# A change to a kernel

A Trainium2 kernel in raw Bass. Each change is traced through the code before it is run; then its result is given, and at the end why.

## The inputs

From the reference program:

~~~python
D_MODEL = 1024
BATCH = 1
SEQ = 256
DEPTH = 2
N_META = 16
DN_HEADS = 4
DN_DK = 128
DN_DV = 128
DN_CONV = 5
DN_CHUNK = 64
DIFF_HEADS = 4
DIFF_D = 64
DIFF_DV = 2 * DIFF_D
MLA_HEADS = 4
MLA_NOPE = 128
MLA_ROPE = 64
MLA_DV = 128
MLA_Q_RANK = 256
MLA_KV_RANK = 128
ROPE_THETA = 10000.0
T5_BUCKETS = 32
T5_MAX_DIST = 128
Q_BLOCK = 128
D_MIX = DN_HEADS * DN_DV + DIFF_HEADS * DIFF_DV + MLA_HEADS * MLA_DV
IN_SPLITS = (
    DN_HEADS * DN_DK,
    DN_HEADS * DN_DK,
    DN_HEADS * DN_DV,
    DN_HEADS * DN_DV,
    2 * DN_HEADS,
    2 * DN_HEADS,
    2 * DIFF_HEADS * DIFF_D,
    2 * DIFF_HEADS * DIFF_D,
    DIFF_HEADS * DIFF_DV,
    MLA_Q_RANK,
    MLA_KV_RANK,
    MLA_ROPE,
)
IN_COLS = 2 * DN_HEADS * DN_DK + 2 * DN_HEADS * DN_DV + 4 * DN_HEADS + 4 * DIFF_HEADS * DIFF_D + DIFF_HEADS * DIFF_DV + MLA_Q_RANK + MLA_KV_RANK + MLA_ROPE
D_FF = 2816
N_EXPERTS = 8
TOP_K = 2
D_FF_EXPERT = 3584
RMS_EPS = 1e-6
~~~

The reference program's inputs, by name, type and shape:

~~~text
x: float32 [1, 256, 1024]
meta_tokens: float32 [16, 1024]
rel_bias_table: float32 [32, 4]
attn_norm_w: float32 [2, 1024]
w_in: float32 [2, 1024, 4048]
dn_conv_w: float32 [2, 5, 1536]
dn_a_log: float32 [2, 2, 4]
dn_dt_bias: float32 [2, 2, 4]
dn_norm_w: float32 [2, 128]
diff_q_norm_w: float32 [2, 64]
diff_k_norm_w: float32 [2, 64]
diff_lambda: float32 [2, 4, 64]
diff_subln_w: float32 [2, 128]
mla_q_lat_norm_w: float32 [2, 256]
mla_w_uq: float32 [2, 256, 768]
mla_kv_lat_norm_w: float32 [2, 128]
mla_w_ukv: float32 [2, 128, 1024]
mla_q_norm_w: float32 [2, 192]
mla_k_norm_w: float32 [2, 192]
w_out: float32 [2, 1536, 1024]
ffn_norm_w: float32 [2, 1024]
ffn_w_gate: float32 [1, 1024, 2816]
ffn_w_up: float32 [1, 1024, 2816]
ffn_w_down: float32 [1, 2816, 1024]
router_w: float32 [1, 1024, 8]
moe_w_gate: float32 [1, 8, 1024, 3584]
moe_w_up: float32 [1, 8, 1024, 3584]
moe_w_down: float32 [1, 8, 3584, 1024]
~~~

## The kernel

This version passes the check below. Parts that the changes do not touch are left out, as marked.

~~~python
import math
from contextlib import ExitStack
import numpy as np
import concourse.bass as bass
from concourse import mybir
F32 = mybir.dt.float32
F32R = mybir.dt.float32r
ALU = mybir.AluOpType
ACT = mybir.ActivationFunctionType
AX = mybir.AxisListType
P = 128
D = 1024
KT = D // P
# ... lines 14 to 21 left out
MR = 64
# ... lines 23 to 28 left out
NEXP = 8
# ... lines 30 to 35 left out
SKEW = 184
SKEW_W = SKEW + T
C_ATT, C_FFN, C_CONV, C_DNN, C_SUB = 0, 8, 16, 76, 77
C_QL, C_KL, C_MQ, C_MQR, C_MK, C_MKR = 78, 80, 81, 82, 83, 84
C_DQ, C_DK, C_AL, C_DT, C_LAM = 85, 86, 87, 88, 89
NPAR = 93
M_ID, M_ONE, M_B64, M_B16, M_TRI, M_TRIM = 0, 1, 2, 3, 4, 6
M_LV = 7
NMAT = M_LV + 2 * LEVELS
# ... lines 45 to 51 stand in the diff
def shape_constants():
    j, i = np.meshgrid(np.arange(P), np.arange(P), indexing="ij")
    mats = np.zeros((P, NMAT, P), np.float32)
    mats[:, M_ID] = j == i
    mats[:, M_ONE] = 1
    mats[:, M_B64] = j // 64 == i // 64
    mats[:, M_B16] = j // META == i // META
    mats[:, M_TRI] = j <= i
    mats[:, M_TRI + 1] = j >= i
# ... lines 61 to 66 left out
    half = MR // 2
    inv = (np.float32(1) / (np.float32(10000) ** (np.arange(half, dtype=np.float32) / np.float32(half)))).astype(np.float32)
# ... lines 69 to 73 left out
    for c in range(half):
        turn[c + half, c] = -1
        turn[c, c + half] = 1
# ... lines 77 to 89 left out
    iota = np.broadcast_to(np.arange(P, dtype=np.float32), (P, P)).copy()
    return {"c_mats": mats, "c_rot": rot, "c_turn": turn, "c_small": small, "c_onehot": onehot, "c_iota": iota}
# ... lines 92 to 111 left out
class Steps:
    def __init__(self, sem, names):
        self.sem, self.names, self.turn = sem, {n: i + 1 for i, n in enumerate(names)}, -1
# ... lines 115 to 117 left out
    def mark(self, inst, *name):
        assert self.order[self.n] == name, (self.order[self.n], name)
        self.n += 1
        inst.then_inc(self.sem, 1)
    def wait(self, eng, layer, *name):
        eng.wait_ge(self.sem, layer * len(self.order) + self.names[name])
class Chain:
    def __init__(self, eng, sem):
        self.eng, self.sem, self.n = eng, sem, 0
    def __call__(self, inst):
        self.n += 1
        inst.then_inc(self.sem, 1)
        self.eng.wait_ge(self.sem, self.n)
def dn_orders():
    pe, act, dve = [], [], []
    act += [("e_beta",), ("e_abs",), ("softplus",), ("e_alog",)]
    dve += [("abs",), ("gates",), ("gate_cols",), ("meta_kqv",)]
# ... lines 135 to 203 left out
def program(nc, a, out):
    ctx = ExitStack()
    with ctx:
        def sem(name):
            return ctx.enter_context(nc.semaphore(name))
# ... lines 209 to 228 left out
        iota = sb("iota", [P, P])
# ... lines 230 to 241 left out
            def put(name, shape, dt=F32):
                size = (int(np.prod(shape[1:])) * 4 + 31) // 32 * 32
                t = nc.alloc_sbuf_tensor_at(name, list(shape), dt, offset=where[0])
                where[0] += size
                assert where[0] <= nc.sbuf_usable_end, (name, where[0])
                return t
            return put, where
        put, mark = region(work)
# ... lines 250 to 268 left out
        put, mark = region(y_at)
        cin = put("cin", [P, 2, 2, T + 4])
        cacc = put("cacc", [P, 2, 2, T])
        u32a = put("u32a", [P, KT, T])
        assert mark[0] <= mixer_end
        put, mark = region(u_at)
# ... lines 275 to 278 left out
        put, mark = region(split_at)
# ... lines 280 to 282 left out
        put, mark = region(y_at)
# ... lines 284 to 291 left out
        put, mark = region(y_at)
# ... lines 293 to 295 left out
        put, mark = region(split_at)
# ... lines 297 to 301 left out
        put, mark = region(qkv_at)
# ... lines 303 to 305 left out
        put, mark = region(u_at)
# ... lines 307 to 311 left out
        put, mark = region(work)
# ... lines 313 to 316 left out
        put, mark = region(work)
# ... lines 318 to 321 left out
        u32_at = (nc.sbuf_usable_end - KT * T * 4) // 64 * 64
        assert mark[0] <= u32_at
        u32 = nc.alloc_sbuf_tensor_at("u32", [P, KT, T], F32, offset=u32_at)
        put, mark = region(work)
        x_hi = put("x_hi", [P, 2, D], F32R)
        x_lo = put("x_lo", [P, 2, D], F32R)
        acc = put("acc", [P, 2, D])
        xe_hi = put("xe_hi", [P, KT, P], F32R)
        xe_lo = put("xe_lo", [P, KT, P], F32R)
        sel = put("sel", [P, 2, P], F32R)
        sel_t = put("sel_t", [P, 2, P], F32R)
        eg = put("eg", [P, 512])
        eh = put("eh", [P, 512])
        et_hi = put("et_hi", [P, 4, P], F32R)
        et_lo = put("et_lo", [P, 4, P], F32R)
        ye_hi = put("ye_hi", [P, D], F32R)
        ye_f = put("ye_f", [P, D])
# ... lines 339 to 345 stand in the diff
        ps = ctx.enter_context(nc.psum_tensor("ps", [P, 8, 512], F32))
        scratch = nc.dram_tensor("bias_rows", (H, P, 544), F32, kind="Internal").ap()
        consts_in = sem("consts_in")
        h_in = sem("h_in")
        bias_sent, bias_in = sem("bias_sent"), sem("bias_in")
        mla_w_in = sem("mla_w_in")
        router_in = sem("router_in")
        out_sent = sem("out_sent")
        raw_full = [sem(f"raw_full{i}") for i in range(RAW_SLOTS)]
        hi_ready, lo_ready, half_used = sem("hi_ready"), sem("lo_ready"), sem("half_used")
        evac = {"act": sem("evacuated_act"), "dve": sem("evacuated_dve")}
        conv_done, conv_act = sem("conv_done"), sem("conv_act")
        pads_done = sem("pads_done")
        squares_ready, squares_used = sem("squares_ready"), sem("squares_used")
        stat_filled, log_taken, rstd_ready, rstd_used = (sem(x) for x in ("stat_filled", "log_taken", "rstd_ready", "rstd_used"))
        u32_ready, uhi_ready, ulo_ready = sem("u32_ready"), sem("uhi_ready"), sem("ulo_ready")
        hid_ready = sem("hid_ready")
        dve_chain, act_chain = sem("dve_chain"), sem("act_chain")
        init_pe, init_dve = sem("init_pe"), sem("init_dve")
        dn_pe, dn_act, dn_dve = (Steps(sem(f"dn_{e}"), o) for e, o in zip(("pe", "act", "dve"), dn_orders()))
        df, ml = [], []
        for l in range(DEPTH):
            o = attention_orders(len(QUERIES[l]), [("lam",)], [("lam",)], [("lam_p",), ("lam",)])
            df.append([Steps(sem(f"df{l}_{e}"), x) for e, x in zip(("pe", "act", "dve"), o)])
            prods = [(k, hh) for k in ("qn", "qr", "kn") for hh in range(H)] + [("v", t) for t in range(3)]
            o = attention_orders(
                len(QUERIES[l]),
                [("proj",) + x for x in prods] + [("kturn",)] + [("qturn", hh) for hh in range(H)],
                [("proj",) + x for x in prods],
                [("kr_w",), ("kr",)] + [("qrot", hh) for hh in range(H)])
            ml.append([Steps(sem(f"ml{l}_{e}"), x) for e, x in zip(("pe", "act", "dve"), o)])
        fr_pe = Steps(sem("fr_pe"), [("logits",)] + [("u", q) for q in range(4)] + [("h", q) for q in range(4)] + [("rank",)])
        fr_act = Steps(sem("fr_act"), [("u", q) for q in range(4)] + [("h", q) for q in range(4)] + [("gate_exp",)])
# ... lines 379 to 385 stand in the diff
            "sel_t_ready", "ye_f_ready", "ye_hi_ready", "ye_ready", "scattered", "acc_added"))
        mat = lambda n: mats[:, n, :]
        ident = mat(M_ID)
        ones = mat(M_ONE)
        bc = lambda ap, axis, n: ap.unsqueeze(axis).to_broadcast(
            list(ap.shape[:axis]) + [n] + list(ap.shape[axis:]))
        heads = lambda ap: ap.rearrange("p (h n) -> p h n", h=H)
        def level_cols(x, n, odd, hh=None):
            size = 1 << n
            flat = x[:, :, :].rearrange("p h n -> p (h n)") if hh is None else x[:, hh, :]
# ... lines 396 to 405 left out
        for l in range(DEPTH):
# ... lines 407 to 409 left out
            for c0 in list(range(0, 2048, 256)) + [COL_CQ]:
                ph["in"].append(group("act", [unit(KT, 256, (0, cols_of(c0, 256)))]))
            ph["in"].append(group("act", [unit(
                KT, 256, (0, cols_of(COL_KV, P)), (P, cols_of(COL_KR, MR)),
                (P + 64, cols_of(COL_BA, 32)), (P + 96, cols_of(COL_BA + 8, 32)))]))
            for c0 in range(COL_DF, COL_CQ, 256):
                ph["in"].append(group("act", [unit(KT, 256, (0, cols_of(c0, 256)))]))
# ... lines 417 to 420 left out
            if l == 0:
                for g in range(11):
                    for kind, consumer in (("gate", "act"), ("up", "dve")):
                        src = a[f"ffn_w_{kind}"][0, :, 256 * g:256 * g + 256].rearrange("(k p) n -> p k n", p=P)
                        ph[kind].append(group(consumer, [unit(KT, 256, (0, src))]))
                for g in range(4):
                    mem = []
                    for k0, nk in ((0, 8), (8, 7), (15, 7)):
                        src = a["ffn_w_down"][0, k0 * P:(k0 + nk) * P, 256 * g:256 * g + 256].rearrange("(k p) n -> p k n", p=P)
                        mem.append(unit(nk, 256, (0, src)))
                    ph["down"].append(group("dve", mem))
            plan.append(ph)
        NU = len(units)
# ... lines 434 to 440 left out
        def half(u, i):
# ... lines 442 to 445 left out
        def w_view(tiles, u, i):
            n, _, nk, r = half(u, i)
            return tiles[n % SPLITS][:, 0:r.shape[1]].rearrange("p (k n) -> p k n", k=nk)
        EU = 42
        NPASS = 2
        mslot = lambda k: (NU + k) % RAW_SLOTS
        block = ctx.enter_context(nc.Block())
        def moe_stream(sp):
            def load(n, slot, dst_k, src):
                sp.wait_ge(lo_ready, 2 * (n - RAW_SLOTS + 1))
                v = raw[:, slot, :].rearrange("p (k n) -> p k n", k=dst_k)
                sp.dma_start(v, src).then_inc(raw_full[slot], 16)
            def wide(w, e, c, half):
                v = a[w][0].rearrange("e (k p) (c n) -> e c p k n", p=P, n=512)
                return v[e, c, :, 4 * half:4 * half + 4, :]
            def tall(e, c, half):
                v = a["moe_w_down"][0].rearrange("e (c k p) n -> e c p k n", p=P, k=4)
                return v[e, c, :, 2 * half:2 * half + 2, :]
            def experts(pas):
                with sp.Fori(0, NEXP) as e:
                    base = NU + (pas * NEXP + e) * EU
                    k = 0
                    for w in ("moe_w_gate", "moe_w_up"):
                        for half in range(2):
                            load(base + k, mslot(k), 4, wide(w, e, 0, half))
                            k += 1
                    with sp.Fori(1, 7) as c:
                        for j in range(6):
                            n = base + 4 + (c - 1) * 6 + j
                            if j < 4:
                                load(n, mslot(4 + j), 4, wide(("moe_w_gate", "moe_w_up")[j // 2], e, c, j % 2))
                            else:
                                load(n, mslot(4 + j), 2, tall(e, c - 1, j % 2))
                    for j in range(2):
                        load(base + 40 + j, mslot(40 + j), 2, tall(e, 6, j))
# ... lines 481 to 485 left out
        def _(sp):
            for u, (nk, width, pieces) in enumerate(units):
# ... lines 488 to 490 left out
                for c0, src in pieces:
                    sp.dma_start(v[:, :, c0:c0 + src.shape[2]], src).then_inc(raw_full[u % RAW_SLOTS], 16)
            moe_stream(sp)
            sp.wait_ge(moe_done, 1)
            sp.dma_start(out[0].rearrange("(t p) n -> p t n", p=P), acc[:, :, :]).then_inc(out_sent, 16)
            sp.wait_ge(out_sent, 16)
        @block.gpsimd
        def _(pool):
            for dst, src in ((mats[:, :, :], a["c_mats"]), (rot[:, :, :], a["c_rot"]), (turn[:, :], a["c_turn"]),
# ... lines 500 to 502 left out
                pool.dma_start(dst, src).then_inc(consts_in, 16)
# ... lines 504 to 517 left out
        def _(act):
# ... lines 519 to 521 left out
            def hi_upto(u):
                while split[0] <= min(u, NU - 1):
                    n = split[0]
                    act.wait_ge(raw_full[n % RAW_SLOTS], raw_target[n])
                    for i in range(2):
                        q, _, _, r = half(n, i)
                        if q >= SPLITS:
                            act.wait_ge(half_used, q - SPLITS + 1)
                        nc.scalar.activation(w_hi[q % SPLITS][:, 0:r.shape[1]], r, ACT.Copy).then_inc(hi_ready, 1)
# ... lines 531 to 543 left out
            def hi_of_u(c0, src):
                for k in range(KT):
                    n_u[0] += 1
                    act.wait_ge(u32_ready, n_u[0])
                    nc.scalar.activation(u_hi[:, k, c0:T], src[:, k, c0:T], ACT.Copy).then_inc(uhi_ready, 1)
# ... lines 549 to 553 left out
            for l in range(DEPTH):
# ... lines 555 to 560 left out
                for j, g in enumerate(plan[l]["in"]):
                    u = groups[g][1][-1]
                    hi_upto(min(u + 1, groups[plan[l]["in"][-1]][1][-1]))
                    act.wait_ge(half_used, 2 * u + 2)
# ... lines 565 to 584 left out
                    else:
                        hf = 256 * (j - 14)
# ... lines 587 to 646 left out
                for name, i in S.order[1:]:
# ... lines 648 to 655 left out
                    else:
# ... lines 657 to 659 left out
                        for t, (_, m) in enumerate(KEYS):
                            fin = nc.scalar.activation(pts[0:m, i % 2, t, c0:T], ps[0:m, 4 + t, c0:T], ACT.Copy)
# ... lines 662 to 666 left out
                for k, (_, what, i) in enumerate(S.order[:15]):
                    pe_s.wait(act, 0, "proj", what, i)
                    if what == "v":
                        m = KEYS[i][1]
                        inst = nc.scalar.activation(mv[0:m, i, :], ps[0:m, k % 4, :], ACT.Copy)
                    else:
                        dst = {"qn": mqn, "qr": mqr, "kn": mkn}[what]
                        m = MR if what == "qr" else P
                        inst = nc.scalar.activation(dst[0:m, i, :], ps[0:m, k % 4, 0:T], ACT.Copy)
# ... lines 676 to 679 left out
                for name, i in S.order[15:]:
# ... lines 681 to 688 left out
                    else:
# ... lines 690 to 692 left out
                        for t, (_, m) in enumerate(KEYS):
                            fin = nc.scalar.activation(pts[0:m, i % 2, t, c0:T], ps[0:m, 4 + t, c0:T], ACT.Copy)
# ... lines 695 to 700 left out
                if l == 0:
                    hi_of_u(c0, u32)
                    for j, g in enumerate(plan[l]["gate"]):
                        u = groups[g][1][0]
                        hi_upto(u + 1)
                        act.wait_ge(half_used, 2 * u + 2)
# ... lines 707 to 711 left out
            S = fr_act
            S.begin(0)
            for q in range(8):
                what, t, hf = "uh"[q // 4], q // 2 % 2, q % 2
                fr_pe.wait(act, 0, what, q % 4)
                dst = (x_hi if what == "u" else acc)[:, t, 512 * hf:512 * hf + 512]
                S.mark(nc.scalar.activation(dst, ps[:, FRONT[q % 4], :], ACT.Copy), what, q % 4)
            fr_dve.wait(act, 0, "top")
            S.mark(nc.scalar.activation(rcol[:, 4:6], rcol[:, 4:6], ACT.Exp), "gate_exp")
            def hi(q0, j, m):
                slot = mslot(j // 2)
                if j % 2 == 0:
                    act.wait_ge(raw_full[slot], arrived[slot] + 16 * (m + 1))
                act.wait_ge(half_used, q0 + j - SPLITS + 1)
                nc.scalar.activation(w_hi[(2 * NU + j) % SPLITS][:, :], raw[:, slot, PART * (j % 2):PART * (j % 2) + PART],
                                     ACT.Copy).then_inc(hi_ready, 1)
            def silu(item, c, q_gate):
                act.wait_ge(half_used, q_gate + 1)
                act.wait_ge(eh_ready, 7 * item + c + 1)
                nc.scalar.activation(eg[:, :], ps[:, 0, :], ACT.Silu).then_inc(silu_done, 1)
            def et_high(item, c, q_down):
# ... lines 733 to 767 stand in the diff
                experts(1)
        @block.vector
        def _(dve):
            V = nc.vector
            link = Chain(dve, dve_chain)
            split = [0]
            pieces = []
            jobs = [0]
            applied = [0]
            ulo = [0]
            def lo_upto(u):
                while split[0] <= min(u, NU - 1):
                    n = split[0]
                    for i in range(2):
                        q, _, _, r = half(n, i)
                        dve.wait_ge(hi_ready, q + 1)
                        V.tensor_tensor(w_lo[q % SPLITS][:, 0:r.shape[1]], r, w_hi[q % SPLITS][:, 0:r.shape[1]].bitcast(F32),
                                        ALU.subtract).then_inc(lo_ready, 1)
# ... lines 786 to 810 left out
            def model_norm(l, col, c0, dst):
                cs = slice(c0, T)
                squares(*[h[:, k, cs] for k in range(KT)])
                r = factor(cs)
                for k in range(KT):
# ... lines 816 to 818 left out
            def model_low(c0, src):
                for k in range(KT):
                    ulo[0] += 1
                    dve.wait_ge(uhi_ready, ulo[0])
                    i = V.tensor_tensor(u_lo[:, k, c0:T], src[:, k, c0:T], u_hi[:, k, c0:T].bitcast(F32), ALU.subtract)
# ... lines 824 to 827 left out
            for c, primed in enumerate((eh_ready, turned, et_ready, acc_added)):
                V.memset(cols[:, 54 + c:55 + c], 0.0).then_inc(primed, 1)
            dve.wait_ge(consts_in, 16 * 8)
            V.tensor_copy(table_b[:, :, :], bc(table[:, :], 2, P)).then_inc(init_dve, 1)
# ... lines 832 to 836 left out
            for l in range(DEPTH):
# ... lines 838 to 847 left out
                dve.wait_ge(u32_ready, ulo[0] + KT)
                model_low(0, u32a)
                def conv(j):
# ... lines 851 to 853 left out
                    for tap in range(TAPS):
                        for t in range(2):
                            w = p_(C_CONV + tap * 12 + 2 * j + t)
                            src = cin[:, j % 2, t, tap:tap + T]
                            dst = cacc[:, j % 2, t, :]
                            if tap == 0:
                                i = V.tensor_scalar(dst, src, w, None, ALU.mult)
# ... lines 861 to 899 left out
                S.mark(V.tensor_scalar(a_t[:, :], a_t[:, :], lam[0:8, 7:8], -1.0, ALU.mult, ALU.mult), "gates")
# ... lines 901 to 953 left out
                for s in range(2):
# ... lines 955 to 1016 left out
                    for d in range(2):
                        pe_w("out", s, d)
                        src = heads(ps[:, 4 * d + 2, :])
# ... lines 1020 to 1058 left out
                for name, i in S.order[2:]:
                    q0, m = qt[i % nq]
# ... lines 1061 to 1106 left out
                for hh in range(H):
# ... lines 1108 to 1112 left out
                    S.mark(V.tensor_tensor(mqr[:, hh, :], rt1[:, :], rt2[:, :], ALU.add), "qrot", hh)
                sc = float(192 ** -0.5)
                for name, i in S.order[6:]:
                    q0, m = qt[i % nq]
# ... lines 1117 to 1129 left out
                    else:
                        pe_s.wait(dve, 0, "pv", i)
                        link(V.tensor_copy(y_hi[:, 8 + i, cso], ps[:, 7, 0:T - c0]))
                        S.mark(V.tensor_tensor(y_lo[:, 8 + i, cso], ps[:, 7, 0:T - c0], y_hi[:, 8 + i, cso].bitcast(F32),
                                               ALU.subtract), name, i)
                def add_to_h(g, k):
                    dve.wait_ge(half_used, 2 * groups[g][1][-1] + 2)
                    hs = h[:, 2 * k:2 * k + 2, cso]
                    V.tensor_tensor(hs, hs, ps[:, 2 * (g % 2):2 * (g % 2) + 2, 0:T - c0], ALU.add).then_inc(evac["dve"], 1)
# ... lines 1139 to 1145 left out
                if l == 0:
                    dve.wait_ge(u32_ready, ulo[0] + KT)
                    model_low(c0, u32)
                    for j, g in enumerate(plan[l]["up"]):
# ... lines 1150 to 1152 left out
                        dve.wait_ge(half_used, 2 * u + 2)
# ... lines 1154 to 1157 left out
                        V.tensor_tensor(hid_lo[:, 2 * j:2 * j + 2, :], hid_f[:, j % 2, :, :],
                                        hid_hi[:, 2 * j:2 * j + 2, :].bitcast(F32), ALU.subtract).then_inc(hid_ready, 1)
# ... lines 1160 to 1165 left out
            lg, eq, cand, o1, o2, l2, msk, comb, incl = (rl[:, k, :, :] for k in range(9))
            m1, m2, dl, g1, g2, ix = (rcol[:, 2 * k:2 * k + 2] for k in range(6))
            wide = lambda c: bc(c, 2, NEXP)
            iota8 = bc(iota[:, 0:NEXP], 1, 2)
# ... lines 1170 to 1172 left out
            def first_max(src, top, one):
                link(V.tensor_reduce(top, src, AX.X, ALU.max))
                link(V.tensor_tensor(eq, src, wide(top), ALU.is_equal))
                link(V.scalar_tensor_tensor(cand, eq, -16.0, iota8, ALU.mult, ALU.add))
                link(V.tensor_reduce(ix, cand, AX.X, ALU.min))
                link(V.tensor_scalar(ix, ix, 16.0, None, ALU.add))
                link(V.tensor_tensor(one, iota8, wide(ix), ALU.is_equal))
            first_max(lg, m1, o1)
            link(V.scalar_tensor_tensor(l2, o1, -1e30, lg, ALU.mult, ALU.add))
            first_max(l2, m2, o2)
            S.mark(V.tensor_tensor(dl, m2, m1, ALU.subtract), "top")
            for q in range(4):
                fr_act.wait(dve, 0, "u", q)
                t, hf = q // 2, q % 2
                S.mark(V.tensor_tensor(x_lo[:, t, 512 * hf:512 * hf + 512], ps[:, FRONT[q], :],
                                       x_hi[:, t, 512 * hf:512 * hf + 512].bitcast(F32), ALU.subtract), "u", q)
            S.mark(V.tensor_tensor(msk, o1, o2, ALU.add), "mask")
            fr_act.wait(dve, 0, "gate_exp")
            link(V.tensor_scalar(g1, dl, 1.0, None, ALU.add))
            link(V.reciprocal(g1, g1))
            link(V.tensor_tensor(g2, g1, dl, ALU.mult))
            V.tensor_tensor(eq, o2, wide(g2), ALU.mult)
            link(V.tensor_tensor(comb, o1, wide(g1), ALU.mult))
            link(V.tensor_tensor(comb, comb, eq, ALU.add))
# ... lines 1197 to 1204 stand in the diff
            def lo(q0, j):
                dve.wait_ge(hi_ready, q0 + j + 1)
                V.tensor_tensor(w_lo[(2 * NU + j) % SPLITS][:, :], raw[:, mslot(j // 2), PART * (j % 2):PART * (j % 2) + PART],
                                w_hi[(2 * NU + j) % SPLITS][:, :].bitcast(F32), ALU.subtract).then_inc(lo_ready, 1)
            def hidden(item, c, q_up):
                dve.wait_ge(silu_done, 7 * item + c + 1)
                dve.wait_ge(half_used, q_up + 1)
                dve.wait_ge(turned, 7 * item + c + 1)
                V.tensor_tensor(eh[:, :], eg[:, :], ps[:, 1, :], ALU.mult).then_inc(eh_ready, 1)
            def et_low(item, c):
# ... lines 1215 to 1268 stand in the diff
                experts(1)
            V.memset(cols[:, 59:60], 0.0).then_inc(moe_done, 1)
        @block.tensor
        def _(pe):
            mm = nc.tensor.matmul
            stat = [0]
            piece = [0]
            def three(o, w, x, first, last):
                mm(o, w[0], x[0], start=first, stop=False)
                mm(o, w[1], x[0], start=False, stop=False)
                return mm(o, w[0], x[1], start=False, stop=last)
            def sums(rows, which=M_ONE, width=T):
# ... lines 1281 to 1284 left out
                for i, r in enumerate(rows):
                    piece[0] += 1
                    pe.wait_ge(squares_ready, piece[0])
                    last = mm(ps[:, 4 + k % 2, 0:width], mat(which)[0:r], sq[0:r, (piece[0] - 1) % 4, 0:width],
                              start=(i == 0), stop=(i == len(rows) - 1))
                    last.then_inc(squares_used if i < len(rows) - 1 else stat_filled, 1)
# ... lines 1291 to 1294 left out
            def stream(g, x, cs, kt0=None):
# ... lines 1296 to 1298 left out
                for ui, u in enumerate(mem):
                    before = sum(units[v][0] for v in mem[:ui])
                    for i in range(2):
                        q, k0, nk, _ = half(u, i)
# ... lines 1303 to 1305 left out
                        for t in range(2):
                            for k in range(nk):
                                ws = slice(P * t, P * t + P)
                                last = three(ps[:, 2 * (g % 2) + t, 0:width], (hi_v[:, k, ws], lo_v[:, k, ws]),
                                             (x[0][:, k0 + k, cs], x[1][:, k0 + k, cs]),
                                             k0 + k == 0, ui == len(mem) - 1 and i == 1 and k == nk - 1)
                        last.then_inc(half_used, 1)
# ... lines 1313 to 1322 left out
            for l in range(DEPTH):
# ... lines 1324 to 1328 left out
                sums([P] * KT)
                n_u[0] += KT
                pe.wait_ge(ulo_ready, n_u[0])
                for j, g in enumerate(plan[l]["in"]):
# ... lines 1333 to 1339 left out
                    for t, (k0, m) in enumerate(KEYS):
                        o = ps[0:m, 2 * (g % 2) + t // 2, 256 * (t % 2):256 * (t % 2) + 256]
                        for k in range(KT):
                            w_h, w_l = wv[k // 4]
                            last = three(o, (u_hi[:, k, k0:k0 + m], u_lo[:, k, k0:k0 + m]), (w_h[:, k % 4, :], w_l[:, k % 4, :]),
                                         k == 0, k == KT - 1)
                            if t == 2 and k % 4 == 3:
                                last.then_inc(half_used, 1)
# ... lines 1348 to 1360 left out
                dve_w("gates")
# ... lines 1362 to 1479 left out
                def attention(S, act_s, dve_s, scores_of, v_of, bank_of_scores, first):
                    for name, i in S.order[first:]:
                        if name == "scores":
                            scores_of(i)
                        elif name == "turn":
                            q0, m = qt[i % nq]
# ... lines 1486 to 1505 left out
                def scores_df(i):
                    q0, m = qt[i % nq]
# ... lines 1508 to 1523 left out
                for k, (_, what, i) in enumerate(S.order[:15]):
# ... lines 1525 to 1533 left out
                    else:
                        k0, mk = KEYS[i]
                        wv = w_ukv[:, :].rearrange("p (h n) -> p h n", h=H)[:, :, P:2 * P]
                        fin = mm(heads(ps[0:mk, b, :]), ckv[:, k0:k0 + mk], wv, start=True, stop=True)
# ... lines 1538 to 1547 left out
                def scores_ml(i):
                    q0, m = qt[i % nq]
# ... lines 1550 to 1554 left out
                    mm(ps[0:m, i % 4, 0:T], mqn[:, hh, q0:q0 + m], mkn[:, hh, :], start=True, stop=False)
                    fin = mm(ps[0:m, i % 4, 0:T], mqr[:, hh, q0:q0 + m], mkr[:, hh, :], start=False, stop=True)
# ... lines 1557 to 1561 left out
                sums([P] * KT, width=T - c0)
                if l == 0:
                    n_u[0] += KT
# ... lines 1565 to 1573 left out
            pe.wait_ge(u32_ready, 4 * KT)
            pe.wait_ge(router_in, 16)
            pe.wait_ge(log_taken, stat[0])
            for t in range(2):
                tok = slice(META + P * t, META + P * t + P)
                for k in range(KT):
                    i = mm(ps[:, 0, 8 * t:8 * t + 8], u32[:, k, tok], router[:, k, :], start=(k == 0), stop=(k == KT - 1))
            S.mark(i, "logits")
            for q in range(8):
                what, t, hf = "uh"[q // 4], q // 2 % 2, q % 2
# ... lines 1584 to 1586 left out
                for k in range(4):
                    src = (u32 if what == "u" else h)[:, 4 * hf + k, tok]
                    i = nc.tensor.transpose(ps[:, FRONT[q % 4], P * k:P * k + P], src, ident)
                S.mark(i, what, q % 4)
            fr_dve.wait(pe, 0, "mask")
            msk = rl[:, 6, :, :]
# ... lines 1593 to 1598 left out
            fr_act.wait(pe, 0, "h", 3)
            def pair(j, nk):
                return tuple(w[(2 * NU + j) % SPLITS][:, :].rearrange("p (k n) -> p k n", k=nk) for w in (w_hi, w_lo))
            def wide(q0, j0, bank):
                for i in range(4):
                    pe.wait_ge(lo_ready, q0 + j0 + i + 1)
                    wh, wl = pair(j0 + i, 2)
                    for k in range(2):
                        kt = 2 * i + k
                        last = three(ps[:, bank, :], (xe_hi[:, kt, :], xe_lo[:, kt, :]), (wh[:, k, :], wl[:, k, :]),
                                     kt == 0, kt == KT - 1)
                    last.then_inc(half_used, 1)
            def tall(q0, j0, first, last_one):
                for f in range(4):
                    pe.wait_ge(lo_ready, q0 + j0 + f + 1)
                    wh, wl = pair(j0 + f, 1)
                    for b in range(2):
                        cb = slice(512 * b, 512 * b + 512)
                        last = three(ps[:, 3 + b, :], (et_hi[:, f, :], et_lo[:, f, :]), (wh[:, 0, cb], wl[:, 0, cb]),
                                     first and f == 0, last_one and f == 3)
                    last.then_inc(half_used, 1)
            def turn_hidden(item, c):
                pe.wait_ge(eh_ready, 7 * item + c + 1 + 1)
                pe.wait_ge(et_ready, 7 * item + c + 1)
                for f in range(4):
                    i = nc.tensor.transpose(ps[:, 2, P * f:P * f + P], eh[:, P * f:P * f + P], ident)
                i.then_inc(turned, 1)
            def chunk(item, c, q, first):
                pe.wait_ge(silu_done, 7 * item + c)
                wide(q, 8, 0)
                turn_hidden(item, c - 1)
                pe.wait_ge(eh_ready, 7 * item + c + 1)
# ... lines 1631 to 1673 stand in the diff
                experts(1)
_INPUTS = ["rel_bias_table", "w_in", "mla_w_uq", "mla_w_ukv", "w_out", "ffn_w_gate", "ffn_w_up", "ffn_w_down",
           "router_w", "moe_w_gate", "moe_w_up", "moe_w_down"]
def kernel(**inputs):
    import concourse.bacc as bacc
    from concourse.bass_utils import run_bass_kernel_spmd
    given = {k: np.asarray(v) for k, v in inputs.items()}
    arrays = {k: np.ascontiguousarray(given[k]) for k in _INPUTS}
    arrays["x_t"] = np.ascontiguousarray(given["x"][0].T)
# ... lines 1683 to 1691 left out
~~~

## The check

Each version is built for the chip and then run in the instruction-level simulator with its race detector on. The run must end, and the outputs must be finite and agree with the reference within bounds. A version can fail by a data race, a semaphore race, a deadlock, NaN or inf, wrong values, a read of memory that it has not written, or a refusal by the build. The simulator fills memory that was never written with NaN and refuses most reads of bytes that still belong to an earlier tile. The race detector takes semaphore waits and drains, with what follows from them, as order. Queue order serves between TensorE's matmuls and transposes, except in the row-tile case below; on another engine it does not order a compute instruction's write after an earlier compute instruction's read, whatever the distance. It also counts as data races, when nothing orders them, two engines on one PSUM bank and 32-partition quadrant, reads included; two matmuls from different row tiles of one tiling mode into one bank and quadrant; and two Pool instructions in which different Q7 cores both read or both write the same 16 partitions, the cores being counted from each operand's start partition. A wait on an engine's compute instruction covers its earlier compute instructions. Most reads of SBUF or PSUM bytes last written under another tensor's name are refused, padding included.

## Change 1, to the kernel above

~~~diff
--- before.py
+++ after.py
@@ -45,7 +45,7 @@
 EXP_LN = "natural_log_exp_and_others"
 RAW_SLOTS = 6
 FRONT = (2, 3, 6, 7)
-SCATTER = (5, 6, 7, 0)
+SCATTER = (5, 6, 7, 2)
 UNIT = 2048
 PART = UNIT // 2
 SPLITS = 4
@@ -339,7 +339,8 @@
         ye_lo = put("ye_lo", [P, D], F32R)
         rl = put("rl", [P, 12, 2, NEXP])
         rcol = put("rcol", [P, 16])
-        posp = put("posp", [P, 2, 2, NEXP])
+        posp = put("posp", [P, 2, 2, NEXP + 1])
+        gates = put("gates", [P, 2, NEXP + 1])
         ecol = put("ecol", [P, 2, 2])
         gslot = put("gslot", [P, 1])
         assert mark[0] <= u32_at
@@ -379,7 +380,8 @@
         fr_dve = Steps(sem("fr_dve"), [("logits",), ("top",)] + [("u", q) for q in range(4)] + [("mask",), ("slots",)])
         silu_done, eh_ready, turned, et_hi_ready, et_ready = (sem(x) for x in (
             "silu_done", "eh_ready", "turned", "et_hi_ready", "et_ready"))
-        sel_ready, gathered, xe_hi_ready, xe_lo_ready = (sem(x) for x in ("sel_ready", "gathered", "xe_hi_ready", "xe_lo_ready"))
+        sel_ready, gathered, xe_hi_ready, xe_lo_ready, sel_turned, scatter_zeroed = (sem(x) for x in (
+            "sel_ready", "gathered", "xe_hi_ready", "xe_lo_ready", "sel_turned", "scatter_zeroed"))
         crowd_ready, moe_done = sem("crowd_ready"), sem("moe_done")
         ecol_ready, gslot_ready = sem("ecol_ready"), sem("gslot_ready")
         sel_t_ready, ye_f_ready, ye_hi_ready, ye_ready, scattered, acc_added = (sem(x) for x in (
@@ -733,35 +735,50 @@
                 act.wait_ge(turned, 7 * item + c + 1 + 1)
                 act.wait_ge(half_used, q_down)
                 nc.scalar.activation(et_hi[:, :, :], heads(ps[:, 2, :]), ACT.Copy).then_inc(et_hi_ready, 1)
+            def xe_high(g):
+                act.wait_ge(gathered, 3 * g + 1)
+                nc.scalar.activation(xe_hi[:, :, :].rearrange("p (b k) n -> p b (k n)", b=2), ps[:, 5:7, :],
+                                     ACT.Copy).then_inc(xe_hi_ready, 1)
+            def chunk(item, c, q):
+                for j in range(8, 20):
+                    if j == 16:
+                        silu(item, c, q + 11)
+                        et_high(item, c - 1, q + 8)
+                    hi(q, j, 7 * item + c - (j < 12))
             def experts(pas):
+                xe_high(pas * (NEXP + 1))
                 with act.Fori(0, NEXP) as e:
                     item = pas * NEXP + e
-                    base = NU + item * EU
-                    act.wait_ge(gslot_ready, item + 1)
-                    nc.scalar.activation(sel_t[:, :, :], ps[:, 0, 0:2 * P].rearrange("p (t n) -> p t n", t=2),
-                                         ACT.Copy).then_inc(sel_t_ready, 1)
-                    act.wait_ge(gathered, 3 * item + 2)
-                    nc.scalar.activation(xe_hi[:, :, :].rearrange("p (b k) n -> p b (k n)", b=2), ps[:, 5:7, :],
-                                         ACT.Copy).then_inc(xe_hi_ready, 1)
-                    q0 = 2 * base
-                    for j in range(8):
+                    g = item + pas
+                    q0 = 2 * (NU + item * EU)
+                    for j in range(4):
+                        hi(q0, j, 7 * item)
+                    act.wait_ge(ye_f_ready, g + 1)
+                    nc.scalar.activation(ye_hi[:, :], ye_f[:, :], ACT.Copy).then_inc(ye_hi_ready, 1)
+                    for j in range(4, 8):
                         hi(q0, j, 7 * item)
                     silu(item, 0, q0 + 3)
-                    with act.Fori(1, 7) as c:
-                        q = q0 + (c - 1) * 12
-                        for j in range(8, 20):
-                            if j == 16:
-                                silu(item, c, q + 11)
-                                et_high(item, c - 1, q + 8)
-                            hi(q, j, 7 * item + c - (j < 12))
+                    chunk(item, 1, q0)
+                    act.wait_ge(sel_turned, item + 1)
+                    nc.scalar.activation(sel_t[:, :, :], ps[:, 5, 0:2 * P].rearrange("p (t n) -> p t n", t=2),
+                                         ACT.Copy).then_inc(sel_t_ready, 1)
+                    with act.Fori(2, 6) as c:
+                        chunk(item, c, q0 + (c - 1) * 12)
+                    q = q0 + 60
+                    for j in range(8, 20):
+                        if j == 16:
+                            silu(item, 6, q + 11)
+                            et_high(item, 5, q + 8)
+                        if j == 17:
+                            xe_high(g + 1)
+                        hi(q, j, 7 * item + 6 - (j < 12))
                     q = q0 + 72
-                    hi(q, 8, 7 * item + 6)
-                    hi(q, 9, 7 * item + 6)
-                    hi(q, 10, 7 * item + 6)
+                    for j in range(8, 11):
+                        hi(q, j, 7 * item + 6)
                     et_high(item, 6, q + 8)
                     hi(q, 11, 7 * item + 6)
-                    act.wait_ge(ye_f_ready, item + 1)
-                    nc.scalar.activation(ye_hi[:, :], ye_f[:, :], ACT.Copy).then_inc(ye_hi_ready, 1)
+                act.wait_ge(ye_f_ready, (pas + 1) * (NEXP + 1))
+                nc.scalar.activation(ye_hi[:, :], ye_f[:, :], ACT.Copy).then_inc(ye_hi_ready, 1)
             experts(0)
             act.wait_ge(crowd_ready, 1)
             with act.If(act.value_load(crowd[0:1, 0:1], min_val=0, max_val=1) > 0):
@@ -1197,8 +1214,11 @@
             fr_pe.wait(dve, 0, "rank")
             link(V.tensor_tensor(incl, ps[:, 0, 0:16].rearrange("p (t e) -> p t e", t=2), msk, ALU.mult))
             for p_i in range(2):
-                i = V.tensor_scalar(posp[:, p_i, :, :], incl, -1.0 - P * p_i, None, ALU.add)
-            S.mark(i, "slots")
+                V.tensor_scalar(posp[:, p_i, :, 0:NEXP], incl, -1.0 - P * p_i, None, ALU.add)
+            V.memset(posp[:, :, :, NEXP:NEXP + 1], -1.0)
+            V.memset(gates[:, :, NEXP:NEXP + 1], 0.0)
+            S.mark(V.tensor_copy(gates[:, :, 0:NEXP], comb), "slots")
+            S.wait(dve, 0, "slots")
             link(V.tensor_reduce(cols[:, 58:59], ps[:, 0, 16:24], AX.X, ALU.max))
             V.tensor_scalar(crowd[:, :], cols[:, 58:59], P + 0.5, None, ALU.is_gt).then_inc(crowd_ready, 1)
             dve.wait_ge(crowd_ready, 1)
@@ -1215,54 +1235,105 @@
                 dve.wait_ge(et_hi_ready, 7 * item + c + 1)
                 V.tensor_tensor(et_lo[:, :, :], heads(ps[:, 2, :]), et_hi[:, :, :].bitcast(F32),
                                 ALU.subtract).then_inc(et_ready, 1)
+            def select(g, pas, e):
+                dve.wait_ge(gathered, 3 * g)
+                V.tensor_copy(ecol[:, 0, :], posp[:, pas, :, bass.ds(e, 1)].rearrange("p t o -> p (t o)"))
+                V.tensor_copy(ecol[:, 1, :], gates[:, :, bass.ds(e, 1)].rearrange("p t o -> p (t o)")).then_inc(ecol_ready, 1)
+                dve.wait_ge(ecol_ready, g + 1)
+                for t in range(2):
+                    i = V.tensor_scalar(sel[:, t, :], iota[:, :], ecol[:, 0, t:t + 1], None, ALU.is_equal)
+                i.then_inc(sel_ready, 1)
+            def xe_low(g, half):
+                dve.wait_ge(gathered, 3 * g + 2 + half)
+                V.tensor_copy(xe_lo[:, 4 * half:4 * half + 4, :], heads(ps[:, (7, 5)[half], :])).then_inc(xe_lo_ready, 1)
+            def outputs(k, q_end):
+                if q_end is not None:
+                    dve.wait_ge(half_used, q_end)
+                V.tensor_scalar(ye_f[:, :].rearrange("p (b n) -> p b n", b=2), ps[:, 3:5, :], gslot[:, 0:1], None,
+                                ALU.mult).then_inc(ye_f_ready, 1)
+            def outputs_low(k):
+                dve.wait_ge(ye_hi_ready, k + 1)
+                V.tensor_tensor(ye_lo[:, :], ye_f[:, :], ye_hi[:, :].bitcast(F32), ALU.subtract).then_inc(ye_ready, 1)
+            def add_scattered(k):
+                dve.wait_ge(scattered, k + 1)
+                dve.wait_ge(acc_added, k + 1)
+                for t in range(2):
+                    for hf in range(2):
+                        part = acc[:, t, 512 * hf:512 * hf + 512]
+                        i = V.tensor_tensor(part, part, ps[:, SCATTER[2 * t + hf], :], ALU.add)
+                i.then_inc(acc_added, 1)
+            def chunk(item, c, q):
+                for j in range(8, 20):
+                    if j == 12:
+                        hidden(item, c - 1, q + 7)
+                    if j == 16:
+                        et_low(item, c - 1)
+                    lo(q, j)
             def experts(pas):
-                with dve.Fori(0, NEXP) as e:
-                    item = pas * NEXP + e
-                    base = NU + item * EU
-                    V.tensor_copy(ecol[:, 0, :], posp[:, pas, :, bass.ds(e, 1)].rearrange("p t o -> p (t o)"))
-                    link_e = V.tensor_copy(ecol[:, 1, :], rl[:, 7, :, bass.ds(e, 1)].rearrange("p t o -> p (t o)"))
-                    link_e.then_inc(ecol_ready, 1)
-                    dve.wait_ge(ecol_ready, item + 1)
+                g0 = pas * (NEXP + 1)
+                if pas:
+                    dve.wait_ge(scattered, g0)
+                    dve.wait_ge(ye_ready, g0)
+                V.tensor_scalar(sel_t[:, :, :], bc(iota[:, :], 1, 2), 0.0, None, ALU.mult)
+                V.tensor_scalar(ye_f[:, :].rearrange("p (b n) -> p b n", b=8), bc(iota[:, :], 1, 8), 0.0, None,
+                                ALU.mult).then_inc(scatter_zeroed, 1)
+                dve.wait_ge(scatter_zeroed, pas + 1)
+                if pas:
+                    select(g0, pas, 0)
+                else:
+                    V.tensor_copy(ecol[:, 0, :], posp[:, 0, :, 0])
+                    V.tensor_copy(ecol[:, 1, :], gates[:, :, 0]).then_inc(ecol_ready, 1)
+                    dve.wait_ge(ecol_ready, 1)
                     for t in range(2):
                         i = V.tensor_scalar(sel[:, t, :], iota[:, :], ecol[:, 0, t:t + 1], None, ALU.is_equal)
                     i.then_inc(sel_ready, 1)
-                    dve.wait_ge(gathered, 3 * item + 1)
-                    V.tensor_copy(gslot[:, :], ps[:, 0, 2 * P:2 * P + 1]).then_inc(gslot_ready, 1)
-                    dve.wait_ge(gathered, 3 * item + 3)
-                    V.tensor_copy(xe_lo[:, 0:4, :], heads(ps[:, 7, :]))
-                    V.tensor_copy(xe_lo[:, 4:8, :], heads(ps[:, 2, :])).then_inc(xe_lo_ready, 1)
-                    q0 = 2 * base
-                    for j in range(8):
+                xe_low(g0, 0)
+                xe_low(g0, 1)
+                with dve.Fori(0, NEXP) as e:
+                    item = pas * NEXP + e
+                    g = item + pas
+                    q0 = 2 * (NU + item * EU)
+                    for j in range(4):
                         lo(q0, j)
-                    with dve.Fori(1, 7) as c:
-                        q = q0 + (c - 1) * 12
-                        for j in range(8, 20):
-                            if j == 12:
-                                hidden(item, c - 1, q + 7)
-                            if j == 16:
-                                et_low(item, c - 1)
-                            lo(q, j)
+                    dve.wait_ge(half_used, q0)
+                    V.tensor_scalar(ye_f[:, :].rearrange("p (b n) -> p b n", b=2), ps[:, 3:5, :], gslot[:, 0:1], None,
+                                    ALU.mult).then_inc(ye_f_ready, 1)
+                    lo(q0, 4)
+                    outputs_low(g)
+                    lo(q0, 5)
+                    lo(q0, 6)
+                    add_scattered(g)
+                    lo(q0, 7)
+                    chunk(item, 1, q0)
+                    dve.wait_ge(sel_turned, item + 1)
+                    V.tensor_copy(gslot[:, :], ps[:, 6, 0:1]).then_inc(gslot_ready, 1)
+                    with dve.Fori(2, 6) as c:
+                        chunk(item, c, q0 + (c - 1) * 12)
+                    q = q0 + 60
+                    select(g + 1, pas, e + 1)
+                    for j in range(8, 20):
+                        if j == 12:
+                            hidden(item, 5, q + 7)
+                        if j == 16:
+                            et_low(item, 5)
+                        if j == 18:
+                            xe_low(g + 1, 0)
+                        lo(q, j)
                     q = q0 + 72
                     hidden(item, 6, q + 3)
                     lo(q, 8)
                     lo(q, 9)
                     lo(q, 10)
+                    xe_low(g + 1, 1)
                     et_low(item, 6)
                     lo(q, 11)
-                    dve.wait_ge(half_used, q0 + 2 * EU)
-                    dve.wait_ge(gslot_ready, item + 1)
-                    V.tensor_scalar(ye_f[:, :].rearrange("p (b n) -> p b n", b=2), ps[:, 3:5, :], gslot[:, 0:1], None,
-                                    ALU.mult).then_inc(ye_f_ready, 1)
-                    dve.wait_ge(ye_hi_ready, item + 1)
-                    V.tensor_tensor(ye_lo[:, :], ye_f[:, :], ye_hi[:, :].bitcast(F32), ALU.subtract).then_inc(ye_ready, 1)
-                    dve.wait_ge(scattered, item + 1)
-                    fr_act.wait(dve, 0, "h", 3)
-                    for t in range(2):
-                        for hf in range(2):
-                            part = acc[:, t, 512 * hf:512 * hf + 512]
-                            i = V.tensor_tensor(part, part, ps[:, SCATTER[2 * t + hf], :], ALU.add)
-                    i.then_inc(acc_added, 1)
-                    dve.wait_ge(acc_added, item + 1 + 1)
+                dve.wait_ge(half_used, 2 * (NU + (pas + 1) * NEXP * EU))
+                last = g0 + NEXP
+                dve.wait_ge(gslot_ready, (pas + 1) * NEXP)
+                V.tensor_scalar(ye_f[:, :].rearrange("p (b n) -> p b n", b=2), ps[:, 3:5, :], gslot[:, 0:1], None,
+                                ALU.mult).then_inc(ye_f_ready, 1)
+                outputs_low(last)
+                add_scattered(last)
             experts(0)
             dve.wait_ge(crowd_ready, 1)
             with dve.If(dve.value_load(crowd[0:1, 0:1], min_val=0, max_val=1) > 0):
@@ -1631,43 +1702,68 @@
                 wide(q, 12, 1)
                 pe.wait_ge(et_ready, 7 * item + c + 1)
                 tall(q, 16, first, False)
+            def gather(src, half, bank):
+                for k in range(4):
+                    for t in range(2):
+                        i = mm(ps[:, bank, P * k:P * k + P], src[:, t, P * (4 * half + k):P * (4 * half + k) + P], sel[:, t, :],
+                               start=(t == 0), stop=(t == 1))
+                return i
+            def gather_most(g):
+                pe.wait_ge(sel_ready, g + 1)
+                gather(x_hi, 0, 5)
+                gather(x_hi, 1, 6).then_inc(gathered, 1)
+                gather(x_lo, 0, 7).then_inc(gathered, 1)
+            def gather_rest(g):
+                pe.wait_ge(xe_hi_ready, g + 1)
+                gather(x_lo, 1, 5).then_inc(gathered, 1)
+            def scatter(k):
+                pe.wait_ge(ye_ready, k + 1)
+                for t in range(2):
+                    for hf in range(2):
+                        o = ps[:, SCATTER[2 * t + hf], :]
+                        mm(o, sel_t[:, t, :], ye_hi[:, 512 * hf:512 * hf + 512], start=True, stop=False)
+                        i = mm(o, sel_t[:, t, :], ye_lo[:, 512 * hf:512 * hf + 512], start=False, stop=True)
+                i.then_inc(scattered, 1)
             def experts(pas):
+                g0 = pas * (NEXP + 1)
+                if pas:
+                    pe.wait_ge(acc_added, g0 + 1)
+                gather_most(g0)
+                gather_rest(g0)
                 with pe.Fori(0, NEXP) as e:
                     item = pas * NEXP + e
-                    base = NU + item * EU
-                    pe.wait_ge(sel_ready, item + 1)
-                    pe.wait_ge(acc_added, item + 1)
+                    g = item + pas
+                    q0 = 2 * (NU + item * EU)
+                    pe.wait_ge(xe_hi_ready, g + 1)
+                    pe.wait_ge(xe_lo_ready, 2 * g + 2)
+                    wide(q0, 0, 0)
+                    scatter(g)
+                    wide(q0, 4, 1)
+                    pe.wait_ge(acc_added, g + 1 + 1)
+                    chunk(item, 1, q0, True)
                     for t in range(2):
-                        nc.tensor.transpose(ps[:, 0, P * t:P * t + P], sel[:, t, :].bitcast(F32), ident)
+                        nc.tensor.transpose(ps[:, 5, P * t:P * t + P], sel[:, t, :].bitcast(F32), ident)
                     for t in range(2):
-                        i = mm(ps[:, 0, 2 * P:2 * P + 1], sel[:, t, :].bitcast(F32), ecol[:, 1, t:t + 1], start=(t == 0), stop=(t == 1))
-                    i.then_inc(gathered, 1)
-                    for src, banks in ((x_hi, (5, 6)), (x_lo, (7, 2))):
-                        for k in range(KT):
-                            for t in range(2):
-                                i = mm(ps[:, banks[k // 4], P * (k % 4):P * (k % 4) + P], src[:, t, P * k:P * k + P], sel[:, t, :],
-                                       start=(t == 0), stop=(t == 1))
-                        i.then_inc(gathered, 1)
+                        i = mm(ps[:, 6, 0:1], sel[:, t, :].bitcast(F32), ecol[:, 1, t:t + 1], start=(t == 0), stop=(t == 1))
+                    i.then_inc(sel_turned, 1)
+                    with pe.Fori(2, 6) as c:
+                        chunk(item, c, q0 + (c - 1) * 12, False)
+                    q = q0 + 60
+                    pe.wait_ge(silu_done, 7 * item + 6)
+                    wide(q, 8, 0)
+                    turn_hidden(item, 5)
+                    pe.wait_ge(eh_ready, 7 * item + 7)
+                    wide(q, 12, 1)
                     pe.wait_ge(sel_t_ready, item + 1)
                     pe.wait_ge(gslot_ready, item + 1)
-                    pe.wait_ge(xe_hi_ready, item + 1)
-                    pe.wait_ge(xe_lo_ready, item + 1)
-                    q0 = 2 * base
-                    wide(q0, 0, 0)
-                    wide(q0, 4, 1)
-                    chunk(item, 1, q0, True)
-                    with pe.Fori(2, 7) as c:
-                        chunk(item, c, q0 + (c - 1) * 12, False)
+                    gather_most(g + 1)
+                    pe.wait_ge(et_ready, 7 * item + 7)
+                    tall(q, 16, False, False)
+                    gather_rest(g + 1)
                     turn_hidden(item, 6)
                     pe.wait_ge(et_ready, 7 * item + 7 + 1)
                     tall(q0 + 72, 8, False, True)
-                    pe.wait_ge(ye_ready, item + 1)
-                    for t in range(2):
-                        for hf in range(2):
-                            o = ps[:, SCATTER[2 * t + hf], :]
-                            mm(o, sel_t[:, t, :], ye_hi[:, 512 * hf:512 * hf + 512], start=True, stop=False)
-                            i = mm(o, sel_t[:, t, :], ye_lo[:, 512 * hf:512 * hf + 512], start=False, stop=True)
-                    i.then_inc(scattered, 1)
+                scatter(g0 + NEXP)
             experts(0)
             pe.wait_ge(crowd_ready, 1)
             with pe.If(pe.value_load(crowd[0:1, 0:1], min_val=0, max_val=1) > 0):
~~~

### Trace

1. Hunks in order.
- `SCATTER` changes from (5,6,7,0) to (5,6,7,2).
- `posp` gets a ninth column per row, and `gates` [P,2,9] is new.
- Semaphores `sel_turned` and `scatter_zeroed` are new.
- ACT: `ye_hi` for the previous expert moves into the next expert's head. `sel_t` is read from bank 5 after chunk 1. `xe_high(g+1)` sits in chunk 6.
- DVE front end: fills `posp` and `gates`.
- DVE experts: `sel_t` and `ye_f` are zeroed, the first select and `xe_low` run before the loop, output and accumulate run at the head, `gslot` is written after chunk 1, and the next select runs before chunk 6.
- PE: gather for g+1 runs inside expert g, scatter(g) after the first `wide`, and a last scatter after the loop.

2. Space: `posp` goes from 128 to 144 bytes, padded to 160, and `gates` takes 72, padded to 96. The growth is 128 bytes per partition. The total stands in unseen lines and cannot be formed.

3. Are the ninth columns written before being read? `V.memset(posp[:, :, :, NEXP:NEXP + 1], -1.0)` and the `gates` memset precede the marked `tensor_copy`, and `S.wait(dve, 0, "slots")` covers all of them. `comb` and `incl` come through `link`. `select(g + 1, pas, e + 1)` reaches index 8 at e=7, inside nine. The column -1 matches no iota value, so the last dummy gather selects nothing.

4. Prologue, pas=0. DVE writes `sel_t` and `ye_f` as iota times 0, waits `scatter_zeroed`>=1, writes `ecol`, waits `ecol_ready`>=1, and writes `sel`. PE waits `sel_ready`>=1 and gathers into 5, 6 (gathered=1) and 7 (gathered=2). ACT reads 5 and 6 after gathered>=1, and PE puts the rest into 5 after `xe_hi_ready`>=1 (gathered=3). DVE reads 7 at gathered>=2 and 5 at >=3. Banks 6 and 7 were FRONT banks. Their DVE readers precede `sel_ready`, and their ACT readers precede `fr_act.wait(pe, 0, "h", 3)`. That same line covers the `acc` write, whose direct DVE wait was removed: DVE's add follows `scattered`, which follows PE's wait. No disorder here.

5. Expert 0 head, g=0, q0=2·NU. ACT does `hi` 0..3, then waits `ye_f_ready`>=1. DVE does `lo` 0..3, waits `half_used`>=q0 (all dense halves), then runs `V.tensor_scalar(ye_f..., ps[:, 3:5, :], gslot[:, 0:1], None, ALU.mult)`.
Who has written `gslot` by now? The only printed write in the new DVE code is `V.tensor_copy(gslot[:, :], ps[:, 6, 0:1]).then_inc(gslot_ready, 1)`. It comes after `chunk(item, 1, q0)` and after `sel_turned`>=item+1, later in the same trip. In the old code the write stood at each expert's top, before the use, with `gslot_ready`>=item+1 waited. The prologue zeroes `sel_t` and `ye_f` but not `gslot`. The head instruction is unconditional, so at item 0 it overwrites the zeroed `ye_f` using an operand with no writer under its name.
`gslot` is put in the `work` region, which other tensors use earlier, so its bytes are either never written or left under another name. The zero `sel_t` would not help: the read itself is refused, and a NaN in `ye_f` times zero stays NaN. Left-out lines could hold an initialisation, but none is printed and the old code needed none.

6. Are banks 3 and 4 a separate problem at that read? Bank 3 holds the front transposes. Bank 4 was written by `sums` for at least part of its columns; whether all 512 were written lies in left-out lines. This is not used for the verdict.

7. Deadlock at the head? PE does `wide(q0,0,0)`, which needs `lo` 0..3, then `scatter(0)` waits `ye_ready`>=1. DVE does `lo` 4 (ACT's `hi` 4 follows `ye_hi`, and its slot is free after `half_used` q0+1), then `outputs_low` waits `ye_hi_ready`>=1 and sets `ye_ready`. `lo` 5 and 6 need `hi` 5 and 6, which need q0+2 and q0+3 from the first wide. `add_scattered` waits `scattered`>=1, then `lo` 7, after which `wide(q0,4,1)` finishes. No cycle.

8. Counts of `acc_added`: the priming memset gives 1. `add_scattered(0)` waits >=1 and makes 2, and PE waits g+2=2 before chunk 1. At g=7 it waits 8 and makes 9. The numbers agree.

9. Bank 2 as the fourth scatter bank: its preceding readers are `et_high` and `et_low` of chunk 6, both before `et_ready`, which PE waits on ahead of the last `tall`. The next writer, `turn_hidden`, follows `acc_added`>=g+2. Ordered.

10. Mid expert. The transposes of `sel` go to bank 5 and the gate column to bank 6, after that `acc_added` wait. ACT reads 5 and DVE reads 6 after `sel_turned`. `gather_most(g+1)` rewrites both only after `sel_t_ready` and `gslot_ready`. `select(g+1)` overwrites `sel` and `ecol` after gathered>=3g+3 and after `sel_turned`, so PE's reads are over.
The overwrite of `gslot` follows DVE's own read in the head through `ye_hi_ready`. From item 1 on, the head's read is ordered behind the `gslot` write, because PE waited `gslot_ready` before the `half_used` increments that DVE awaits.

11. Expert 0, chunk 6, q=q0+60. PE gathers after `wide(q,12,1)`. ACT at j=17 needs only gathered>=4, which does not depend on `tall`. DVE at j=18 needs gathered>=5, also before `tall`. `hi` 18 needs `half_used` q+15, given by the second wide. `gather_rest` follows `tall`, and `xe_low(g+1,1)` stands after `lo` 8..10 of the tail, whose slots `tall` frees. `xe_hi` is rewritten after all `wide` reads of it, since PE completes matmuls in program order, as the Trainium skill's TensorE page states. `hidden(6,q+3)` waits q0+76, the exact count after the second wide. No hang.

12. After the loop, `ye_f` waits `half_used` for 8 experts and `gslot_ready`>=8. `scatter(8)` waits `ye_ready`>=9, matching the nine outputs. Pass 1 is conditional, and its entry waits match g0=9.

13. Weighing: waits and banks check out throughout. One fault is certain on every schedule, at the first expert's head: `gslot` is read as a scalar before its first write. NaN in the output would be the consequence if the read itself were let through, so the unwritten read ranks first. The forecast is a refusal of that read.

Verdict before the run: it reads memory that it has not written, or goes out of bounds (chance of passing: 6 in 100).

### Result

The version read memory that it had not written, or went out of bounds.

~~~text
RuntimeError: Attempt to read data for sbuf tensor gslot_173 (id: 130) accessed memory that's potentially conflicting with
  - y_hi_88 (line 244, 
~~~

## Trying a fix

Step 5 found this fault: the refused `gslot_173` (id 130) is the scalar of the head's `ye_f` write, unwritten at item 0. Its bytes conflict with `y_hi_88`; the cut line 244 belongs there. Pass entry must zero `gslot` and banks 3 and 4, whose contents step 6 leaves open.

~~~diff
--- before.py
+++ after.py
@@ -1275,4 +1275,6 @@
                     dve.wait_ge(scattered, g0)
                     dve.wait_ge(ye_ready, g0)
+                V.memset(gslot[:, :], 0.0)
+                V.memset(ps[:, 3:5, :], 0.0)
                 V.tensor_scalar(sel_t[:, :, :], bc(iota[:, :], 1, 2), 0.0, None, ALU.mult)
                 V.tensor_scalar(ye_f[:, :].rearrange("p (b n) -> p b n", b=8), bc(iota[:, :], 1, 8), 0.0, None,
~~~

Both memsets precede the `scatter_zeroed` increment that DVE awaits, so the first head reads zeros under the right names. The waits on "gate_exp" and "rank" put earlier users of banks 3 and 4 behind; in pass 1 `scattered` and `ye_ready` do so. No count or space changes. PE first writes these banks after `acc_added`. The remaining risk is a later fault the refusal hid, in the moved gathers or in left-out lines. Chance of passing: 84 in 100.

The patched version passed the check.

The run confirms that the refused read is gone and that nothing else it reached fails the check. Pass 1 is conditional, and the result does not show whether it ran; the patched version was not run on a chip. Zeroing `gslot` cures the fault, with no added wait. "Pass entry must zero" is too wide: pass 1 finds `gslot` written by pass 0, and the bank memset, not tested alone, is not shown to be needed. The prologue's zeroing of `ye_f` remains, though the head overwrites it.

## Why change 1 failed

The deciding rule stands in the check: most reads of SBUF or PSUM bytes last written under another tensor's name are refused, this scalar read of `gslot` among them. In the original kernel the `gslot` write stood at each expert's top, ahead of its use and of `dve.wait_ge(gslot_ready, item + 1)`.

Harm on a chip is unclear (not run): the factor would be a stale value, but `sel_t` is zero, so only an infinity or NaN in `ye_f` would reach `acc`.

The trace in hindsight. The forecast was right. Step 5 decided it, by asking who had written `gslot` before the head's read at item 0.

Step 13 overreaches: "NaN in the output would be the consequence if the read itself were let through". The message puts `y_hi` under those bytes, so the factor is likely stale finite data, and zero `sel_t` would then give zero for finite bank contents.

Step 9 names only the chunk 6 readers of bank 2, which does not cover item 0, where the readers are the front end's.

Step 6 left bank 4 open because it rests on left-out lines; the patched version zeroes banks 3 and 4, so its run does not settle that. Step 13's "waits and banks check out throughout" passes over this open point.

To carry over. When a loop is software-pipelined so that a use moves ahead of its write within a trip, list every operand that the first trip reads and find its first write; zeroing the result does not help if the same instruction overwrites it.
